# A change to a kernel

A Trainium2 kernel in raw Bass. Each change is traced through the code before it is run; then its result is given, and at the end why.

## The inputs

From the reference program:

~~~python
D_MODEL = 1024
BATCH = 1
SEQ = 256
DEPTH = 2
N_MEM = 256
HEAD_DIM = 64
SWA_HEADS = 8
SWA_KV_HEADS = 2
SWA_GROUP = SWA_HEADS // SWA_KV_HEADS
WINDOW = 128
SB_HEADS = 8
SB_BLOCK = 128
HGRN_HEAD_DIM = 128
HGRN_HEADS = D_MODEL // HGRN_HEAD_DIM
HGRN_CHUNK = 32
XA_HEADS = 4
XA_HEAD_DIM = D_MODEL // XA_HEADS
D_FF = 128 * ((8 * D_MODEL // 3 + 127) // 128)
CONV_WIDTH = 3
ROPE_THETA = 10000.0
EPS = 1e-6
N_EVEN = (DEPTH + 1) // 2
N_ODD = DEPTH // 2
SWA_Q_W = SWA_HEADS * HEAD_DIM
SWA_KV_W = SWA_KV_HEADS * HEAD_DIM
SB_W = SB_HEADS * HEAD_DIM
AB_IN = SWA_Q_W + 2 * SWA_KV_W + 3 * SB_W
AB_OUT = SWA_Q_W + SB_W
N_MIXERS = 2
POOL_WINDOWS = (2, 4, 8, 16)
POOL_GROUPS = len(POOL_WINDOWS)
POOL_GROUP_DIM = D_MODEL // POOL_GROUPS
N_HEADS = 16
N_KV_GROUPS = 4
HEADS_PER_GROUP = N_HEADS // N_KV_GROUPS
HEAD_DIM_2 = D_MODEL // N_HEADS
Q_DIM = N_HEADS * HEAD_DIM_2
KV_DIM = N_KV_GROUPS * HEAD_DIM_2
N_BRANCHES = 3
CMP_STRIDE = 16
CMP_BLOCK = 2 * CMP_STRIDE
def setup_inputs(seed=0):
    out = dict(first_inputs(seed))
    for name, value in second_inputs(seed + 1).items():
        if name != "x":
            out[name + "_2"] = value
    return out
def setup_inputs(seed=0):
    import zlib
    import numpy as np
    out = dict(_drawn_inputs(seed))
    spreads = {}
    factors = {'norm_cross': 8.0,
     'norm_mem': 5.31,
     'swa_q_norm': 5.954,
     'swa_k_norm': 7.579,
     'hgrn_o_norm': 3.441,
     'xa_q_norm': 8.0,
     'xa_k_norm': 7.681,
     'nsa_pe_k_2': 23.017,
     'nsa_pe_v_2': 3.737,
     'swa_sinks': 8.0}
    for name, (base, spread) in spreads.items():
        noise = np.random.default_rng([zlib.crc32(name.encode()), seed]).standard_normal(out[name].shape)
        drawn = base * np.exp(spread * noise) if base else spread * noise
        out[name] = __import__('jax').numpy.asarray(drawn.astype(out[name].dtype))
    for name, factor in factors.items():
        out[name] = (out[name] * factor).astype(out[name].dtype)
    return out
~~~

## The kernel

This version passes the check below. Parts that the changes do not touch are left out, as marked.

~~~python
from contextlib import ExitStack
import concourse.bass as bass
import numpy as np
from concourse import mybir
F32 = mybir.dt.float32
F32R = mybir.dt.float32r
I32 = mybir.dt.int32
U32 = mybir.dt.uint32
ALU = mybir.AluOpType
ACT = mybir.ActivationFunctionType
AX = mybir.AxisListType.X
P = 128
# ... lines 13 to 17 left out
QUARTERS = 4
# ... lines 19 to 61 left out
PHASES, PER_EXPERT, SLOTS = plan()
# ... lines 63 to 68 left out
for _name, _n in [("ident", 128), ("ones", 128), ("ones64", 128), ("rot", 128), ("dup0", 128), ("dup1", 128),
                  ("ge", 128), ("invf", 1), ("eps6", 1), ("eps5", 1), ("cend_cos", 15), ("cend_sin", 15), ("cmp_mask", 30),
# ... lines 71 to 84 left out
def build(nc, stream, x_in, mem_in, pos_in, params, consts, stage_consts, w1_in, out):
    ctx = ExitStack()
    with ctx:
# ... lines 88 to 98 left out
        def sem(name):
            return ctx.enter_context(nc.semaphore(name))
# ... lines 101 to 127 left out
        ps = ctx.enter_context(nc.psum_tensor("ps", [P, 8, 512], F32))
        assert used[0] <= nc.sbuf_base, (used[0], nc.sbuf_base)
        def C(name, a=0, n=None):
            at, size = CONST[name]
            return const[:, at + a:at + (size if n is None else a + n)]
        def R(name, a=0, n=1):
            return par[:, PARAM[name][0] + a:PARAM[name][0] + a + n]
        def W(block, n=1):
            return work[:, block * BLK:(block + n) * BLK]
# ... lines 137 to 153 left out
        dve_step = sem("dve_step")
        act_step = sem("act_step")
# ... lines 156 to 170 left out
        norm_scaled = sem("norm_scaled")
        hi_done = sem("hi_done")
# ... lines 173 to 187 left out
        xa_rstd = sem("xa_rstd")
        rope_rot = sem("rope_rot")
        heads_ready = sem("heads_ready")
        dup_ready = sem("dup_ready")
        dup_copied = sem("dup_copied")
        v_turned = sem("v_turned")
        v_copied = sem("v_copied")
        scores_ready = sem("scores_ready")
        mask_rounded = sem("mask_rounded")
        negmax_ready = sem("negmax_ready")
        exp_done = sem("exp_done")
        probs_ready = sem("probs_ready")
        pt_ready = sem("pt_ready")
        pt_copied = sem("pt_copied")
        pv_done = sem("pv_done")
        o_drained = sem("o_drained")
        z_ready = sem("z_ready")
        z_masked = sem("z_masked")
        soft_ready = sem("soft_ready")
        sb_exp = sem("sb_exp")
        sp_ready = sem("sp_ready")
        cs_ready = sem("cs_ready")
        d_ready = sem("d_ready")
        a_ready = sem("a_ready")
        sb_pv_done = sem("sb_pv_done")
        hg_lb = sem("hg_lb")
        hg_lb_exp = sem("hg_lb_exp")
        hg_lb_ready = sem("hg_lb_ready")
        hg_scan = sem("hg_scan")
        hg_turned = sem("hg_turned")
        hg_kept = sem("hg_kept")
        hg_sig = sem("hg_sig")
        hg_kf = sem("hg_kf")
        hg_log = sem("hg_log")
        hg_d = sem("hg_d")
        hg_e = sem("hg_e")
# ... lines 224 to 229 stand in the diff
        hg_osum = sem("hg_osum")
        hg_orstd = sem("hg_orstd")
        gates_ps = sem("gates_ps")
        gates_ready = sem("gates_ready")
        cmp_dup = sem("cmp_dup")
        cmp_cols = sem("cmp_cols")
        cmp_hidden = sem("cmp_hidden")
        cmp_bias = sem("cmp_bias")
        cmp_silu = sem("cmp_silu")
        cmp_kv = sem("cmp_kv")
        cmp_kv_copied = sem("cmp_kv_copied")
        cmp_rot = sem("cmp_rot")
        cmp_roped = sem("cmp_roped")
        cmp_scores = sem("cmp_scores")
        cmp_shifted = sem("cmp_shifted")
        cmp_exp = sem("cmp_exp")
        cmp_probs = sem("cmp_probs")
        cmp_turned = sem("cmp_turned")
        cmp_ready = sem("cmp_ready")
        nsa_roped = sem("nsa_roped")
        keys_swapped = sem("keys_swapped")
        logits_t = sem("logits_t")
        logits_kept = sem("logits_kept")
        logits_ps = sem("logits_ps")
        top2_diff = sem("top2_diff")
        top2_exp = sem("top2_exp")
        cw_diag = sem("cw_diag")
        cw_ps = sem("cw_ps")
        cw_ready = sem("cw_ready")
        few_tok = sem("few_tok")
        few_turned = sem("few_turned")
        few_act_hi = sem("few_act_hi")
        few_x_hi = sem("few_x_hi")
        picked = sem("picked")
        counts_ps = sem("counts_ps")
# ... lines 265 to 289 left out
            return t[:, 2 * n * P:2 * (n + 1) * P]
        FEW_TOK_ACT = 8 * BLK
        FEW_TAKE = 24 * BLK
        FEW_TOK_HI, FEW_TOK_LO = few_r[:, 0:2048], few_r[:, 4096:6144]
        FEW_Y_HI, FEW_Y_LO = few_r[:, 3072:4096], few_r[:, 8192:9216]
        FEW_GIVE = 40 * BLK
        few_take = lambda e, tt: few_r[:, FEW_TAKE + e * 256 + tt * P:FEW_TAKE + e * 256 + (tt + 1) * P]
        slot_weight = lambda e: small[:, 480 + e:481 + e]
        FEW_GATE = 48 * BLK
        SWA_U, XA_U, NSA_U = 0, (4, 6), 8
        SWA_O, SB_O, XA_O, NSA_O = 0, 4, (8, 10), 12
        PROBS = [Wc(10752, 1024), Wc(11776, 1024), hf[:, 0:1024]]
        MEAN_BANK = (4, 0, 3, 0)
        STATS = (0, 32, 576)
        PT = [probs_t[:, 1024 * i:1024 * (i + 1)] for i in range(2)]
        NSA_SLOTS = (4, 5, 0, 1, 2, 3, 6, 8, 7, 9)
        ROPED = (0, 2, 4, 6, 12, 16)
        ROPE_BANK = (3, 4, 5, 6, 3, 4)
        CMP_LANE = 66
        CMP_COLS = (20 * BLK, 24 * BLK)
        CMP_V = Wc(8192, P)
        CMP_P = Wc(8704, 1024)
        CMP_PT = Wc(9728, 1024)
        HG_D = [hg_d0[:, :], hg_d1[:, :], hf[:, :]]
        HG_ROUNDS = ["diag", 7, 0, 1, 2, 3, 4, 5, 6]
        HG_OUT = [W((2 * s + 8) if s < 4 else (2 * s - 8 if s < 8 else 2 * s), 2) for s in range(16)]
        SCORE_BANK = (0, 6)
        ident = ident_r[:, :].bitcast(F32)
        halves = lambda t, half: t.rearrange("p (n t) -> p n t", t=2 * half)
        hg_tiles = lambda t: t.rearrange("p (h n t) -> p h n t", h=8, n=2)
        HG_A = W(40, 12).rearrange("p (h n t) -> p h n t", h=8, n=3)
        SB_T = [Wc(4608 + 1024 * i, 1024) for i in range(4)]
        SB_Z = [sb_z[:, 1024 * i:1024 * (i + 1)] for i in range(3)] + [W(14, 4)]
        def place(kind, h):
            return (h % 2) * 2 + h // 2
        def sb_bank(u):
# ... lines 326 to 332 stand in the diff
        def xa_bank(pair):
            return 4 + 2 * pair
        def mem_hi(c):
            return alo[:, c * BLK:(c + 1) * BLK]
        def mem_lo(c):
            return alo[:, (8 + c) * BLK:(9 + c) * BLK] if c < 6 else ahi[:, (2 + c) * BLK:(3 + c) * BLK]
        def units(kind):
            if kind == "swa":
                return [(g, qt, 0) for g in range(2) for qt in range(2)]
            if kind == "nsa":
                return [(g, qt, br) for g in range(4) for qt in range(2) for br in range(2)]
            assert False, kind
        def score_scale(kind):
            return 256 ** -0.5 if kind == "xa" else 64 ** -0.5
        def o_bank(kind, o):
            return 4 + o % 2
        def hi_at(g, odd=0):
            return (g + odd * PER_EXPERT) % DEPTH
        def at_least(eng, s, value):
            if not (isinstance(value, int) and value <= 0):
                eng.wait_ge(s, value)
        def source_of(g):
            p = g - PHASES["nsa_in"].g
            if 0 <= p < len(NSA_SLOTS):
                return PHASES["nsa_in"].g + NSA_SLOTS[p]
            for layer in range(2):
                s = g - PHASES[f"kv{layer}"].g
                if 4 <= s < 12:
                    return g + 4 if s < 8 else g - 4
            s = g - PHASES["hg_in"].g
            return g + 4 if 0 <= s < 4 else (g - 4 if 4 <= s < 8 else g)
        def expert_pairs(eng, body):
            with eng.Fori(0, EXPERTS // 2) as pair:
                for odd in range(2):
                    body(pair * 2 + odd, odd)
        def wait_lo(eng, g, e=0):
# ... lines 369 to 423 left out
        @block.scalar
        def _(act):
            chain = [0]
            def link(ins):
                chain[0] += 1
                ins.then_inc(act_step, 1)
                act.wait_ge(act_step, chain[0])
            def split_hi(g, e=0, odd=0):
                act.wait_ge(raw_loaded[g % RAWS], e * (16 * PER_EXPERT // RAWS) + 16 * (g // RAWS + 1))
                if g >= DEPTH:
                    act.wait_ge(slot_used, e * PER_EXPERT + (g - DEPTH + 1))
                nc.scalar.activation(whi[hi_at(g, odd)][:, :], raw[g % RAWS][:, :], ACT.Copy).then_inc(hi_ready, 1)
            def split_phase(name, then=None):
                ph = PHASES[name]
                for s in range(ph.n):
                    split_hi(ph.g + s + DEPTH)
                    if then is not None and s in then:
                        then[s]()
            def load_log_exp():
                act.preload_act_table_set("natural_log_exp_and_others")
            def norm_act(n, count, eps):
                act.wait_ge(sums_ready, n + 1)
                link(nc.scalar.activation(rstd[:, :], ps[:, 7, 0:BLK], ACT.Ln, scale=1.0 / count, bias=eps_ap(eps)))
                nc.scalar.activation(rstd[:, :], rstd[:, :], ACT.Exp, scale=-0.5).then_inc(rstd_ready, 1)
            def round_quarter(c, src):
                nc.scalar.activation(hh[:, c * 512:(c + 1) * 512], src[:, c * 512:(c + 1) * 512], ACT.Copy).then_inc(hi_done, 1)
            def rms_act(n):
                norm_act(n, D, 1e-6)
                for c in range(QUARTERS):
                    act.wait_ge(norm_scaled, QUARTERS * HI_AT[n] + c + 1)
                    round_quarter(c, hf)
            def layer_norm_act(i):
                last = i >= 2
                for c in range(QUARTERS):
                    act.wait_ge(ln_centred, QUARTERS * i + c + 1)
                    nc.scalar.activation(hf[:, c * 512:(c + 1) * 512], x[:, c * 512:(c + 1) * 512], ACT.Square).then_inc(squares_ready, 1)
# ... lines 460 to 466 stand in the diff
                    if c and not last:
                        act.wait_ge(x_ready, QUARTERS * i + c)
                        round_quarter(c - 1, x)
            def eps_ap(eps):
                return C("eps6") if eps == 1e-6 else C("eps5")
            def load_exp():
                act.preload_act_table_set("exp_and_others")
            def exponentials(kind, u, nk, bank):
                act.wait_ge(negmax_ready, u + 1)
                probs, s0, scores = PROBS[u % 3], STATS[u % 3], banks(bank)
                if kind == "swa":
                    nc.scalar.activation(small[:, s0 + 12:s0 + 16], small[:, s0 + 8:s0 + 12], ACT.Exp)
                for h in range(4):
                    ins = nc.scalar.activation(probs[:, h * 256:h * 256 + nk], scores[:, h * 256:h * 256 + nk],
                                               ACT.Exp, scale=score_scale(kind), bias=small[:, s0 + h:s0 + h + 1],
                                               accum_out=small[:, s0 + 4 + h:s0 + 5 + h])
                ins.then_inc(exp_done, 1)
            def softmax_act(kind, u0, between=None):
                if kind != "nsa":
                    load_exp()
                if between is not None:
                    between[-1]()
                us = units(kind)
                for step in range(len(us) + 2):
                    if step < len(us):
                        exponentials(kind, u0 + step, P * key_tiles(kind, us[step][1]), SCORE_BANK[(u0 + step) % 2])
                    if step >= 2:
                        u = u0 + step - 2
                        nk = P * key_tiles(kind, us[step - 2][1])
                        act.wait_ge(pt_ready, u + 1)
                        at_least(act, pv_done, u - 1)
                        nc.scalar.activation(r3(PT[u % 2], 4)[:, :, 0:nk], r3(banks(2), 4)[:, :, 0:nk], ACT.Copy).then_inc(pt_copied, 1)
                    if between is not None and step in between:
                        between[step]()
                if kind != "swa":
                    load_log_exp()
# ... lines 503 to 523 left out
            def xa_act(layer, before):
# ... lines 525 to 535 left out
                def head_rstd_of(n, block, bank, banks_read):
                    act.wait_ge(xa_sums, 3 * layer + n)
                    r = W(block, 2 * banks_read)
                    link(nc.scalar.activation(r, banks(bank, banks_read), ACT.Ln, scale=1.0 / 256, bias=C("eps6")))
                    nc.scalar.activation(r, r, ACT.Exp, scale=-0.5).then_inc(xa_rstd, 1)
# ... lines 541 to 582 left out
            def swa_rstd():
                act.wait_ge(head_sums, 1)
                link(nc.scalar.activation(W(23, 5), banks(3, 3)[:, 0:5 * BLK], ACT.Ln, scale=1.0 / 64, bias=C("eps6")))
                nc.scalar.activation(W(23, 5), W(23, 5), ACT.Exp, scale=-0.5).then_inc(head_rstd, 1)
            split_phase("ab_in", {3: swa_rstd})
            def sb_small(u):
                act.wait_ge(z_masked, u + 1)
                link(nc.scalar.activation(SB_T[u], SB_Z[u], ACT.Abs))
                nc.scalar.activation(SB_T[u], SB_T[u], ACT.Exp, scale=-1.0).then_inc(sb_exp, 1)
            softmax_act("swa", SWA_U, {u - 1: lambda u=u: sb_small(u) for u in range(4)})
            for u in range(4):
                act.wait_ge(sb_exp, u + 1)
                nc.scalar.activation(SB_T[u], SB_T[u], ACT.Ln, bias=1.0).then_inc(soft_ready, 1)
# ... lines 596 to 609 left out
            hg = PHASES["hg_in"]
            def gates_of_f():
                act.wait_ge(banks_drained, hg.e + 4)
                nc.scalar.activation(W(32, 8), W(8, 8), ACT.Sigmoid, scale=-1.0)
                nc.scalar.activation(W(8, 8), W(8, 8), ACT.Sigmoid).then_inc(hg_sig, 1)
            def log_decays():
                load_log_exp()
                act.wait_ge(hg_sig, 1)
                act.wait_ge(hg_lb_ready, 1)
                for h in range(8):
                    ins = nc.scalar.activation(HG_D[0][:, h * BLK:(h + 1) * BLK], W(8 + h), ACT.Ln,
                                               scale=small[:, 440 + h:441 + h], bias=small[:, 432 + h:433 + h])
                ins.then_inc(hg_log, 1)
                act.wait_ge(hg_log, 1)
                nc.scalar.activation(HG_D[1], HG_D[0], ACT.Exp).then_inc(hg_e, 1)
            def decay_factors(k):
                act.wait_ge(hg_d, k - 1)
                d = HG_D[k % 3]
                if HG_ROUNDS[k] == 0:
                    nc.scalar.activation(hg_tiles(d)[:, :, 0, :], hg_tiles(d)[:, :, 0, :], ACT.Exp)
                    nc.scalar.activation(hg_tiles(d)[:, :, 1, :], hg_tiles(W(8, 8))[:, :, 1, :], ACT.Exp).then_inc(hg_e, 1)
                else:
                    nc.scalar.activation(d, d, ACT.Exp).then_inc(hg_e, 1)
            for s in range(hg.n):
                if s >= 8:
                    act.wait_ge(slot_used, hg.g + s + 1)
                    act.wait_ge(banks_drained, hg.e + s)
                    nc.scalar.activation(HG_OUT[s], ps[:, (hg.g + s) % BANKS, :], ACT.Copy).then_inc(banks_drained, 1)
                split_hi(hg.g + s + DEPTH)
                if s == 3:
                    gates_of_f()
                if s == 4:
                    log_decays()
                if s == 9:
                    act.wait_ge(hg_s, 3)
                    nc.scalar.activation(HG_A[:, :, 1, :], r3(banks(4), 8), ACT.Copy).then_inc(hg_a, 1)
                if 6 <= s <= 13 and s != 8:
                    decay_factors(s - 4 if s < 8 else s - 5)
                if 10 <= s <= 13:
                    j = s - 10
                    act.wait_ge(hg_turned, j + 1)
                    nc.scalar.activation(r3(hg_values[:, :], 2)[:, :, j * 256:(j + 1) * 256], r3(ps[:, 3, :], 2), ACT.Copy).then_inc(hg_kept, 1)
# ... lines 652 to 667 stand in the diff
            ffn_act(1, True)
            for g in range(QUARTERS):
                act.wait_ge(acc_drained, QUARTERS + g + 1)
                nc.scalar.activation(pool_sums(1)[:, 2 * g:2 * g + 2, POOL_PAD:POOL_PAD + 1], xb(2 * g, 2).rearrange("p (b t) -> p b t", b=2)[:, :, 0:1],
                                     ACT.Copy).then_inc(pool_first, 1)
            for g in range(QUARTERS):
                act.wait_ge(pool_mixed, g + 1)
                round_quarter(g, hf)
                nc.scalar.activation(x[:, g * 512:(g + 1) * 512], x[:, g * 512:(g + 1) * 512], ACT.Copy, scale=ALPHA).then_inc(pool_scaled, 1)
            split_phase("pool")
            layer_norm_act(0)
            act.dma_start(stage[:, :], stage_consts[STAGE["nsa"]]).then_inc(stage_loaded, 16)
            act.dma_start(Wc(8192, 4480), w1_in).then_inc(w1_loaded, 16)
            ffn_act(2, False)
            layer_norm_act(1)
            def branch_gates():
                act.wait_ge(gates_ps, 1)
                nc.scalar.activation(small[:, 64:160], ps[:, 7, 0:96], ACT.Sigmoid).then_inc(gates_ready, 1)
            def cmp_hidden_silu():
                act.wait_ge(cmp_bias, 1)
                hidden = [ps[:, 7, 128 + 128 * br:192 + 128 * br].rearrange("p (g n) -> p g n", g=4)[:, :, 0:NCMP] for br in range(2)]
                nc.scalar.activation(small[:, 160:220].rearrange("p (g n) -> p g n", g=4), hidden[0], ACT.Silu, bias=small[:, 280:281])
                nc.scalar.activation(CMP_V.rearrange("p (g n) -> p g n", g=4)[:, :, 0:NCMP], hidden[1], ACT.Silu,
                                     bias=small[:, 281:282]).then_inc(cmp_silu, 1)
                load_exp()
            def cmp_exponentials():
                act.wait_ge(cmp_shifted, 1)
                rows = CMP_P.rearrange("p (a c) -> p a c", c=32)[:, :, 0:NCMP]
                nc.scalar.activation(rows, rows, ACT.Exp).then_inc(cmp_exp, 1)
            def cmp_probs_kept():
                act.wait_ge(cmp_turned, 1)
                nc.scalar.activation(CMP_PT, banks(5), ACT.Copy).then_inc(cmp_ready, 1)
            split_phase("nsa_in", {2: branch_gates, 4: cmp_hidden_silu, 7: cmp_exponentials, 8: cmp_probs_kept})
            act.wait_ge(v_turned, 10)
            nc.scalar.activation(W(24, 2), ps[:, 4, :], ACT.Copy)
            act.wait_ge(v_turned, 11)
# ... lines 704 to 714 left out
            def few_keep_y(e):
                act.wait_ge(slot_used, e * PER_EXPERT + (FIRST + PER_EXPERT))
                at_least(act, spread_out, e * 2)
                nc.scalar.activation(FEW_Y_HI, banks(3), ACT.Identity, scale=slot_weight(e)).then_inc(y_hi, 1)
# ... lines 719 to 765 left out
        def _(pe):
# ... lines 767 to 771 left out
            def keep_warm(bank, n):
                for _ in range(n):
                    mm(ps[:, bank, 0:BLK], zero[:, :], zero[:, :].unsqueeze(1).to_broadcast([P, 2, P]), start=True, stop=True)
            def proj_slot(ph, s, e=0, h=None, odd=0, idle=0, norm=None, first=0, src=None):
# ... lines 776 to 780 left out
                if norm is not None:
                    keep_warm(bank, 6)
                    pe.wait_ge(rstd_ready, norm + 1)
                keep_warm(bank, idle)
# ... lines 785 to 830 left out
            def sums_pe(src, bank, wait):
                for b in range(NB):
                    if b % 2 == 0:
                        wait(b // 2)
                    last = mm(ps[:, bank, 0:BLK], C("ones"), src[:, b * BLK:(b + 1) * BLK], start=(b == 0), stop=(b == NB - 1))
# ... lines 836 to 838 left out
            def layer_norm_pe(i, wait, idle):
                sums_pe(x, MEAN_BANK[i], wait).then_inc(mean_ready, 1)
                keep_warm(7, idle)
# ... lines 842 to 919 left out
            def xa_pe(layer, h):
                kv, u0 = PHASES[f"kv{layer}"], XA_U[layer]
                mem = lambda c: (mem_hi(c), mem_lo(c))
                def head_sums_of(src, heads, bank):
                    for n in heads:
                        for b in range(2):
                            last = mm(ps[:, bank + n // 2, (n % 2) * 256:(n % 2 + 1) * 256], C("ones"),
# ... lines 927 to 996 left out
            def swa_sums():
                pe.wait_ge(head_sq, 1)
                for b in range(5):
                    last = mm(ps[:, 3 + b // 2, (b % 2) * 256:(b % 2 + 1) * 256], C("ones64"), W(18 + b), start=True, stop=True)
                last.then_inc(head_sums, 1)
            def swa_half_turns():
                pe.wait_ge(rope_in, 1)
                for b in range(5):
                    last = mm(ps[:, 3 + b // 2, (b % 2) * 256:(b % 2 + 1) * 256], C("rot"), W(b), start=True, stop=True)
                last.then_inc(rope_rot, 1)
            def swa_key_copies():
                pe.wait_ge(heads_ready, 1)
                for g in range(2):
                    last = mm(ps[:, 3, g * 256:(g + 1) * 256], C(f"dup{g}"), W(4), start=True, stop=True)
# ... lines 1011 to 1037 left out
            keep_warm(7, 8)
            for u in range(4):
# ... lines 1040 to 1042 left out
                for h in range(2):
                    lo_t, hi_t = sp_t[:, h * 512:h * 512 + 256], sp_t[:, h * 512 + 256:h * 512 + 512]
                    mm(ps[:, bank + h, 0:256], C("ge"), lo_t, start=True, stop=False)
                    mm(ps[:, bank + h, 0:256], C("ones"), hi_t, start=False, stop=True)
                    last = mm(ps[:, bank + h, 256:512], C("ge"), hi_t, start=True, stop=True)
                last.then_inc(cs_ready, 1)
            pe.wait_ge(o_drained, 4)
            for u in range(4):
                keep_warm(7, 8 if u == 0 else 4)
# ... lines 1052 to 1057 left out
                                  PT[u % 2][:, h * 512 + kt * 256:h * 512 + (kt + 1) * 256], start=(kt == 0), stop=(kt == 1))
                last.then_inc(sb_pv_done, 1)
            proj_pe("ab_out", 2, {1: lambda: norm_pe(1)})
            xa_pe(0, 3)
            norm_pe(3)
            ffn_pe(0, 6, norm=3, idle=18)
            norm_pe(4)
            hg = PHASES["hg_in"]
            def hg_turn_values(j):
                pe.wait_ge(banks_drained, hg.e + 9 + j)
                at_least(pe, hg_kept, j)
                for tt in range(2):
                    for b in range(2):
                        last = turn(ps[:, 3, (tt * 2 + b) * P:(tt * 2 + b + 1) * P], W(16 + 2 * j + b)[:, tt * P:(tt + 1) * P])
                last.then_inc(hg_turned, 1)
            def hg_scores(k):
                lv, d = HG_ROUNDS[k], HG_D[k % 3]
                pairs = [(0, 1)] if lv == 0 else [(0, 0), (1, 1)]
                if k == 0:
                    pe.wait_ge(hg_kf, 1)
                    pe.wait_ge(banks_drained, hg.e + 8)
                else:
                    pe.wait_ge(hg_x, k)
                    pe.wait_ge(hg_a, k)
                for h in range(8):
                    for n, (ks, qs) in enumerate(pairs):
                        keys = W(32 + h) if lv in ("diag", 7) else d[:, h * BLK:(h + 1) * BLK]
                        queries = W(h) if lv == "diag" else d[:, h * BLK:(h + 1) * BLK]
                        col = h * len(pairs) + n
                        last = mm(ps[:, 4 + col // 4, (col % 4) * P:(col % 4 + 1) * P], keys[:, ks * P:(ks + 1) * P],
                                  queries[:, qs * P:(qs + 1) * P], start=True, stop=True)
                last.then_inc(hg_s, 1)
            def after_hg_slot(s):
                hg_scores(s - 7)
                if 9 <= s <= 12:
                    hg_turn_values(s - 9)
# ... lines 1094 to 1118 stand in the diff
            ffn_pe(1, 12, norm=7, idle=18)
            keep_warm(7, 24)
            ph = PHASES["pool"]
            wait_lo(pe, ph.g)
            hi, lo = whi[hi_at(ph.g)], wlo[ph.g % RAWS]
            pe.wait_ge(banks_drained, ph.e)
            for g in range(4):
                keep_warm(7, 0 if g else 20)
                pe.wait_ge(h_ready, QUARTERS * 12 + g + 1)
                for b in range(2):
                    for c in range(2):
                        w = slice(((g * 2 + b) * 2 + c) * P, ((g * 2 + b) * 2 + c + 1) * P)
                        m = slice((2 * g + c) * BLK, (2 * g + c + 1) * BLK)
                        last = split_mm(ps[:, g, b * BLK:(b + 1) * BLK], hi[:, w], lo[:, w], hh[:, m], hl[:, m],
                                        c == 0, c == 1)
                last.then_inc(pool_ps if g < 3 else slot_used, 1)
            layer_norm_pe(0, lambda c: pe.wait_ge(pool_added, c + 1) if c < 3 else pe.wait_ge(banks_drained, ph.e + 1), 12)
            ffn_pe(2, 14, norm=8, idle=22)
            layer_norm_pe(1, lambda c: pe.wait_ge(acc_drained, QUARTERS * 2 + c + 1), 12)
            e_nsa = PHASES["nsa_in"].e
            def branch_gates():
                pe.wait_ge(w1_loaded, 16)
                for tt in range(2):
                    for c in range(NB):
                        last = mm(ps[:, 7, tt * 48:(tt + 1) * 48], x[:, c * BLK + tt * P:c * BLK + (tt + 1) * P],
                                  Wc(12288 + c * 48, 48), start=(c == 0), stop=(c == NB - 1))
                last.then_inc(gates_ps, 1)
            def group_copies():
                pe.wait_ge(banks_drained, e_nsa + 2)
                for br in range(2):
                    for g in range(4):
                        last = mm(ps[:, 3 + g // 2 + 2 * br, (g % 2) * 256:(g % 2 + 1) * 256], C(f"dup{g % 2}"),
                                  W(8 + 2 * br + g // 2), start=True, stop=True)
                last.then_inc(cmp_dup, 1)
            def half_turn(n, p):
                pe.wait_ge(banks_drained, e_nsa + p + 1)
                if n >= 4:
                    pe.wait_ge(nsa_roped, n - 3)
                for b in range(2):
                    last = mm(ps[:, ROPE_BANK[n], b * 256:(b + 1) * 256], C("rot"), W(ROPED[n] + b), start=True, stop=True)
# ... lines 1159 to 1174 left out
            def compressed_half_turn():
                half_turn(3, 5)
                pe.wait_ge(cmp_kv_copied, 1)
                mm(ps[:, 7, 352:412], C("rot"), small[:, 288:348], start=True, stop=True).then_inc(cmp_rot, 1)
# ... lines 1179 to 1226 left out
            keep_warm(7, 24)
# ... lines 1228 to 1231 left out
            keep_warm(7, 4)
# ... lines 1233 to 1240 left out
            keep_warm(7, 14)
            pe.wait_ge(picked, 1)
            ind = small[:, 608:624]
            mm(ps[:, 1, 0:16], C("ge"), ind, start=True, stop=True)
            mm(ps[:, 1, 0:8], C("ones"), ind[:, 8:16], start=False, stop=True, skip_group_check=True)
            mm(ps[:, 1, 16:24], C("ones"), ind[:, 0:8], start=True, stop=False)
            last = mm(ps[:, 1, 16:24], C("ones"), ind[:, 8:16], start=False, stop=True)
            last.then_inc(counts_ps, 1)
            keep_warm(7, 14)
# ... lines 1250 to 1358 left out
            with pe.Else():
                pe.wait_ge(x_tokens, 1)
                pe.wait_ge(cw_diag, 1)
                for n in range(4):
                    last = mm(ps[:, n, :], C("ones"), Wc(n * 512, 512), start=True, stop=True)
# ... lines 1364 to 1393 left out
            keep_warm(7, 8)
            layer_norm_pe(3, lambda c: pe.wait_ge(acc_drained, QUARTERS * 3 + c + 1), 12)
        @block.vector
        def _(dve):
            chain, order = [0], [dve_step]
            V = nc.vector
            def step(ins):
                chain[0] = chain[0] + 1
                ins.then_inc(order[0], 1)
            def sync():
                dve.wait_ge(order[0], chain[0])
# ... lines 1405 to 1443 left out
            def staged(*stages):
                done = {}
                for t in range(QUARTERS + len(stages) - 1):
                    for j, stage_of in enumerate(stages):
                        c = t - j
                        if 0 <= c < QUARTERS:
                            if j:
                                dve.wait_ge(order[0], done[j - 1, c])
                            stage_of(c)
                            done[j, c] = chain[0]
            def to_hi(src):
                return lambda c: step(V.tensor_copy(q4(hh, c), q4(src, c)))
            def to_lo(src):
                return lambda c: V.tensor_tensor(q4(hl, c), q4(src, c), q4(hh, c).bitcast(F32), ALU.subtract).then_inc(h_ready, 1)
            def split_h(src):
                staged(to_hi(src), to_lo(src))
            def low_quarter(c, src):
                to_lo(src)(c)
            def rms_norm(n, src, gain, at):
                dve.wait_ge(rstd_ready, n + 1)
                for c in range(QUARTERS + 1):
                    if c < QUARTERS:
# ... lines 1466 to 1468 left out
                        ins.then_inc(norm_scaled, 1)
                    if c:
                        dve.wait_ge(hi_done, QUARTERS * HI_AT[n] + c)
                        low_quarter(c - 1, hf)
            def layer_norm(i, g_at, last=False):
# ... lines 1474 to 1480 left out
                for c in range(QUARTERS + 2):
                    if c < QUARTERS:
# ... lines 1483 to 1485 left out
                        ins.then_inc(norm_scaled, 1)
                    if c >= 2 and not last:
                        dve.wait_ge(hi_done, QUARTERS * HI_AT[f"ln{i}"] + c - 1)
                        low_quarter(c - 2, x)
# ... lines 1490 to 1594 left out
            def xa(layer, before):
                mem, kv, u0 = W(24, 8), PHASES[f"kv{layer}"], XA_U[layer]
                out = PHASES[before]
                def mem_halves():
# ... lines 1599 to 1603 left out
                    staged(mem_to_hi, mem_to_lo)
# ... lines 1605 to 1669 left out
            V.tensor_copy(ident_r[:, :], C("ident")).then_inc(zero_ready, 1)
# ... lines 1671 to 1676 left out
            link(V.tensor_scalar(ang, ang, C("invf"), None, ALU.mult))
# ... lines 1678 to 1751 left out
            hg = PHASES["hg_in"]
# ... lines 1753 to 1762 left out
                V.tensor_tensor_scan(W(8, 8), hf[:, :], HG_D[0], 0.0, ALU.mult, ALU.add).then_inc(hg_scan, 1)
            def decays(k):
                lv, d = HG_ROUNDS[k], HG_D[k % 3]
                dve.wait_ge(hg_scan, 1)
                dve.wait_ge(hg_e, 1)
                if k >= 4:
                    dve.wait_ge(hg_s, k - 2)
                if lv == 0:
                    V.tensor_tensor(hg_tiles(d)[:, :, 0, :], hg_tiles(b)[:, :, 0, P - 1:P].to_broadcast([P, 8, P]),
                                    hg_tiles(b)[:, :, 0, :], ALU.subtract).then_inc(hg_d, 1)
                else:
                    half = P >> lv
                    middle = halves(b, half)[:, :, half - 1:half].to_broadcast([P, NB * BLK // (2 * half), half])
                    step(V.tensor_tensor(halves(d, half)[:, :, 0:half], middle, halves(b, half)[:, :, 0:half], ALU.subtract))
                    V.tensor_tensor(halves(d, half)[:, :, half:2 * half], halves(b, half)[:, :, half:2 * half], middle,
                                    ALU.subtract).then_inc(hg_d, 1)
            def weigh(k):
                lv, d = HG_ROUNDS[k], HG_D[k % 3]
                half = P >> lv if lv else P
                dve.wait_ge(hg_e, k)
                if lv == 7:
                    dve.wait_ge(banks_drained, hg.e + 8)
                else:
                    step(V.tensor_tensor(halves(d, half)[:, :, 0:half], halves(d, half)[:, :, 0:half], halves(key, half)[:, :, 0:half],
                                         ALU.mult))
                V.tensor_tensor(halves(d, half)[:, :, half:2 * half], halves(d, half)[:, :, half:2 * half],
                                halves(q, half)[:, :, half:2 * half], ALU.mult).then_inc(hg_x, 1)
            def keep(k):
                lv = HG_ROUNDS[k]
                if lv == 0:
                    return
                at = 0 if lv == "diag" else lv
                dve.wait_ge(hg_s, k + 1)
                at_least(dve, hg_a, k)
                mask = stage[:, at * P:(at + 1) * P].bitcast(I32)
                for tt in range(2):
# ... lines 1799 to 1805 stand in the diff
                if s < 8:
                    drain(hg, s, lambda bank, s: V.tensor_copy(HG_OUT[s], ps[:, bank, :]))
                if s == 4:
                    hg_keys()
                if s == 5:
                    scan_decays()
                if 7 <= s <= 14:
                    weigh(s - 6)
                if s == 8:
                    dve.wait_ge(stage_loaded, 32)
                    sync()
                if s >= 8:
                    keep(s - 8)
                if s in (6, 7):
                    decays(s - 4)
                if 9 <= s <= 13:
                    decays(s - 5)
            keep(8)
            def gated(c):
                dve.wait_ge(hg_osq, c + 1)
                step(V.scalar_tensor_tensor(out=W(16 + 2 * c, 2), in0=ps[:, c, :], scalar=R("o_norm"), in1=W(24 + 2 * c, 2),
# ... lines 1827 to 1838 stand in the diff
            pad = POOL_PAD
            sums = [pool_sums(i) for i in range(2)]
            for i in range(2):
                step(V.memset(sums[i][:, :, 0:pad], 0.0))
            dve.wait_ge(stage_loaded, 48)
            xp = x[:, :].rearrange("p (b t) -> p b t", b=NB)
            own = lambda t, g: t[:, 2 * g:2 * g + 2]
            def double(n):
                def stage_of(g):
                    if n == 0:
                        step(V.tensor_tensor(own(sums[1], g)[:, :, pad + 1:], own(xp, g)[:, :, 1:], own(xp, g)[:, :, 0:BLK - 1], ALU.add))
                    elif n <= g:
                        old, new = own(sums[n % 2], g), own(sums[(n + 1) % 2], g)
                        if n == 1:
                            dve.wait_ge(pool_first, g + 1)
                        step(V.tensor_tensor(new[:, :, pad:], old[:, :, pad:], old[:, :, pad - (1 << n):pad + BLK - (1 << n)], ALU.add))
                return stage_of
            def shorter(g):
                head = own(sums[(g + 1) % 2], g)[:, :, pad:pad + 16]
                if g == 0:
                    dve.wait_ge(pool_first, 1)
                step(V.scalar_tensor_tensor(out=head, in0=head, scalar=float(2 << g), in1=stage[:, g * BLK:g * BLK + 16].unsqueeze(1).to_broadcast([P, 2, 16]),
                                            op0=ALU.mult, op1=ALU.mult))
            def mixed(g):
                V.scalar_tensor_tensor(out=r3(q4(hf, g), 2), in0=own(sums[(g + 1) % 2], g)[:, :, pad:], scalar=1.0 / (2 << g), in1=own(xp, g),
                                       op0=ALU.mult, op1=ALU.subtract).then_inc(pool_mixed, 1)
            def low(g):
                dve.wait_ge(hi_done, QUARTERS * HI_AT["pool"] + g + 1)
                low_quarter(g, hf)
            staged(double(0), double(1), double(2), double(3), shorter, mixed, low)
            for g in range(4):
                if g < 3:
                    dve.wait_ge(pool_ps, g + 1)
                else:
                    dve.wait_ge(slot_used, PHASES["pool"].g + 1)
                dve.wait_ge(pool_scaled, g + 1)
# ... lines 1875 to 1910 left out
            def cmp_rope():
                dve.wait_ge(cmp_rot, 1)
                dve.wait_ge(cmp_kv_copied, 1)
                rope(small[:, 288:348], ps[:, 7, 352:412], 4, C("cend_cos"), C("cend_sin"), small[:, 348:408]).then_inc(cmp_roped, 1)
            def cmp_softmax():
# ... lines 1916 to 1918 left out
                for n in range(4):
                    qt, odd = n // 2, n % 2
                    step(V.scalar_tensor_tensor(out=rows[:, 8 * n:8 * n + 8, :],
                                                in0=ps[:, 6 + odd, qt * 120:(qt + 1) * 120].rearrange("p (a n) -> p a n", n=NCMP),
                                                scalar=64 ** -0.5, in1=C("cmp_mask", qt * 15, 15).unsqueeze(1).to_broadcast([P, 8, NCMP]),
# ... lines 1924 to 1931 left out
                for n in range(4):
# ... lines 1933 to 1935 left out
                    step(V.scalar_tensor_tensor(out=coef, in0=coef, scalar=C("cmp_any", qt, 1), in1=gates[:, :, :, odd, 0],
# ... lines 1937 to 1987 left out
            for tt in range(2):
                link(V.tensor_scalar(small[:, 576 + 8 * tt:584 + 8 * tt], C("iota8"), small[:, 480 + 8 * tt:481 + 8 * tt],
                                     small[:, 506 + tt:507 + tt], ALU.is_equal, ALU.mult))
                link(V.tensor_scalar(small[:, 592 + 8 * tt:600 + 8 * tt], C("iota8"), small[:, 481 + 8 * tt:482 + 8 * tt],
# ... lines 1992 to 2002 left out
            with dve.If(few_flag(dve)):
                def take_of(n):
                    place_at = 448 + (n % 2) * 8 + n // 2
                    return V.tensor_scalar(few_take(n // 2, n % 2), C("places"), small[:, place_at:place_at + 1], None, ALU.is_equal)
# ... lines 2007 to 2086 left out
            with dve.Else():
# ... lines 2088 to 2103 left out
                c0 = chain[0]
                with dve.Fori(0, EXPERTS) as e:
                    for part in range(2):
                        gu = PHASES[f"moe_gu{part}"]
                        for s in range(gu.n):
                            j = part * HALF + s
                            bank, f = pair_bank(j), Wc(2048 + 256 * (j % 4), 256)
                            chain[0] = e * (4 * HALF) + (c0 + 2 * j)
# ... lines 2112 to 2121 left out
            chain[0], order[0] = 0, last_step
# ... lines 2123 to 2147 left out
def _constants():
# ... lines 2149 to 2158 left out
    c = {
        "ident": np.eye(P), "ones": np.ones((P, P)), "ones64": (i[:, None] // 64 == i[None] // 64), "rot": rot,
        "dup0": i[:, None] == (i[None] % 64), "dup1": i[:, None] == 64 + (i[None] % 64),
        "ge": i[:, None] >= i[None], "invf": lane, "eps6": np.full((P, 1), 1e-6), "eps5": np.full((P, 1), 1e-5),
# ... lines 2163 to 2230 left out
~~~

## The check

Each version is built for the chip and then run in the instruction-level simulator with its race detector on. The run must end, and the outputs must be finite and agree with the reference within bounds. A version can fail by a data race, a semaphore race, a deadlock, NaN or inf, wrong values, a read of memory that it has not written, or a refusal by the build. The simulator fills memory that was never written with NaN and refuses most reads of bytes that still belong to an earlier tile.

## Change 1, to the kernel above

~~~diff
--- before.py
+++ after.py
@@ -224,6 +224,8 @@
         hg_x = sem("hg_x")
         hg_s = sem("hg_s")
         hg_a = sem("hg_a")
+        hg_first_half = sem("hg_first_half")
+        hg_ln = sem("hg_ln")
         hg_o = sem("hg_o")
         hg_osq = sem("hg_osq")
         hg_gate = sem("hg_gate")
@@ -326,7 +328,7 @@
             return 2 + 2 * (u % 2)
         def key_tiles(kind, qt):
             return 1 if kind != "xa" and qt == 0 else 2
-        HI_AT = {0: 0, 2: 1, 3: 2, 4: 3, 6: 4, 7: 5, "pool": 6, "ln0": 7, "ln1": 8}
+        HI_AT = {0: 0, 2: 1, 3: 2, 4: 3, "hg": 4, 6: 5, 7: 6, "pool": 7, "ln0": 8, "ln1": 9}
         POOL_PAD = 16
         def pool_sums(i):
             return Wc(4352 * i, NB * (POOL_PAD + BLK)).rearrange("p (b t) -> p b t", b=NB)
@@ -460,7 +462,7 @@
                 norm_act(8 + i, D, 1e-5)
                 for c in range(QUARTERS + 1):
                     if c < QUARTERS:
-                        act.wait_ge(norm_scaled, QUARTERS * (6 + i) + c + 1)
+                        act.wait_ge(norm_scaled, QUARTERS * (7 + i) + c + 1)
                         for b in (2 * c, 2 * c + 1):
                             ins = nc.scalar.activation(xb(b), xb(b), ACT.Identity, bias=R("ln_b", 8 * i + b))
                         ins.then_inc(x_ready, 1)
@@ -652,16 +654,34 @@
             act.wait_ge(banks_drained, hg.e + hg.n)
             nc.scalar.activation(W(24, 8), W(24, 8), ACT.Silu).then_inc(hg_gate, 1)
             load_log_exp()
-            for c in range(QUARTERS):
+            def out_squares(c):
                 act.wait_ge(hg_o, c + 1)
                 nc.scalar.activation(hf[:, c * 512:(c + 1) * 512], ps[:, c, :], ACT.Square).then_inc(hg_osq, 1)
-            for c in range(QUARTERS):
+            def out_log(c):
                 act.wait_ge(hg_osum, c + 1)
-                chain[0] += 1
-                nc.scalar.activation(W(8 + 2 * c, 2), ps[:, 4 + c, :], ACT.Ln, scale=1.0 / 128, bias=C("eps6")).then_inc(act_step, 1)
-            for c in range(QUARTERS):
-                act.wait_ge(act_step, chain[0] - 3 + c)
+                nc.scalar.activation(W(8 + 2 * c, 2), ps[:, 4 + c, :], ACT.Ln, scale=1.0 / 128, bias=C("eps6")).then_inc(hg_ln, 1)
+            def out_rstd(c):
+                act.wait_ge(hg_ln, c + 1)
                 nc.scalar.activation(W(8 + 2 * c, 2), W(8 + 2 * c, 2), ACT.Exp, scale=-0.5).then_inc(hg_orstd, 1)
+            def out_round(c):
+                act.wait_ge(norm_scaled, QUARTERS * HI_AT["hg"] + c + 1)
+                round_quarter(c, W(16, 8))
+            out_squares(0)
+            out_squares(1)
+            out_log(0)
+            out_squares(2)
+            out_rstd(0)
+            out_log(1)
+            out_squares(3)
+            out_rstd(1)
+            out_log(2)
+            out_round(0)
+            out_rstd(2)
+            out_log(3)
+            out_round(1)
+            out_rstd(3)
+            out_round(2)
+            out_round(3)
             act.dma_start(stage[:, :], stage_consts[STAGE["pool"]]).then_inc(stage_loaded, 16)
             xa_act(1, "hg_out")
             rms_act(7)
@@ -1094,25 +1114,30 @@
             proj_pe("hg_in", 7, idle=18, norm=4, then={s: lambda s=s: after_hg_slot(s) for s in range(7, hg.n)})
             pe.wait_ge(banks_drained, hg.e + hg.n)
             keep_warm(0, 10)
-            pe.wait_ge(hg_a, len(HG_ROUNDS))
+            pe.wait_ge(hg_first_half, 1)
+            pe.wait_ge(hg_a, len(HG_ROUNDS) - 1)
             pe.wait_ge(hg_kept, 4)
             A = lambda h, n: Wc(10240 + h * 384 + n * P, P)
             V = lambda h, t: hg_values[:, t * 1024 + h * P:t * 1024 + (h + 1) * P]
-            for h in range(8):
-                o = lambda t: ps[:, h // 2, (h % 2) * 256 + t * P:(h % 2) * 256 + (t + 1) * P]
-                mm(o(0), V(h, 0), A(h, 0), start=True, stop=True)
-                mm(o(1), V(h, 0), A(h, 1), start=True, stop=False)
-                last = mm(o(1), V(h, 1), A(h, 2), start=False, stop=True)
-                if h % 2 == 1:
-                    last.then_inc(hg_o, 1)
-            for c in range(QUARTERS):
+            o = lambda h, t: ps[:, h // 2, (h % 2) * 256 + t * P:(h % 2) * 256 + (t + 1) * P]
+            def out_sums(c):
                 pe.wait_ge(hg_osq, c + 1)
                 for h in range(2):
                     last = mm(ps[:, 4 + c, h * 256:(h + 1) * 256], C("ones"), hf[:, c * 512 + h * 256:c * 512 + (h + 1) * 256],
                               start=True, stop=True)
                 last.then_inc(hg_osum, 1)
-            pe.wait_ge(hg_orstd, QUARTERS)
-            keep_warm(7, 16)
+            for h in range(8):
+                mm(o(h, 0), V(h, 0), A(h, 0), start=True, stop=True)
+            pe.wait_ge(hg_a, len(HG_ROUNDS))
+            for c in range(QUARTERS):
+                for h in (2 * c, 2 * c + 1):
+                    mm(o(h, 1), V(h, 0), A(h, 1), start=True, stop=False)
+                    last = mm(o(h, 1), V(h, 1), A(h, 2), start=False, stop=True)
+                last.then_inc(hg_o, 1)
+                if c:
+                    out_sums(c - 1)
+            out_sums(3)
+            keep_warm(3, 4)
             proj_pe("hg_out", 8, then={1: lambda: norm_pe(5)})
             xa_pe(1, 9)
             norm_pe(7)
@@ -1799,7 +1824,10 @@
                     ins = V.copy_predicated(HG_A[:, :, 2 * tt, :], mask.unsqueeze(1).to_broadcast([P, 8, P]),
                                             hg_tiles(banks(4, 4))[:, :, tt, :])
                     if tt == 0:
-                        step(ins)
+                        if k == len(HG_ROUNDS) - 1:
+                            ins.then_inc(hg_first_half, 1)
+                        else:
+                            step(ins)
                 ins.then_inc(hg_a, 1)
             for s in range(hg.n):
                 split_lo(hg.g + s + AHEAD)
@@ -1827,12 +1855,25 @@
                                             op0=ALU.mult, op1=ALU.mult))
             def normed(c):
                 dve.wait_ge(hg_orstd, c + 1)
-                step(V.tensor_tensor(W(16 + 2 * c, 2), W(16 + 2 * c, 2), W(8 + 2 * c, 2), ALU.mult))
+                V.tensor_tensor(W(16 + 2 * c, 2), W(16 + 2 * c, 2), W(8 + 2 * c, 2), ALU.mult).then_inc(norm_scaled, 1)
+            def out_low(c):
+                dve.wait_ge(hi_done, QUARTERS * HI_AT["hg"] + c + 1)
+                low_quarter(c, W(16, 8))
             dve.wait_ge(hg_gate, 1)
-            for c in range(QUARTERS):
-                gated(c)
+            gated(0)
+            gated(1)
+            gated(2)
             sync()
-            staged(normed, to_hi(W(16, 8)), to_lo(W(16, 8)))
+            normed(0)
+            gated(3)
+            sync()
+            normed(1)
+            out_low(0)
+            normed(2)
+            out_low(1)
+            normed(3)
+            out_low(2)
+            out_low(3)
             xa(1, "hg_out")
             rms_norm(7, x, "norm_ffn", 8)
             conv_ffn(1, 1, 1.0)
~~~

### Trace

1. The hunks in order.
   - Semaphores: `hg_first_half` and `hg_ln` are added.
   - `HI_AT`: "hg" takes 4, and the later entries move up by one.
   - `layer_norm_act`: the `norm_scaled` base goes from 6+i to 7+i.
   - ACT output stage: `out_squares`, `out_log`, `out_rstd` and `out_round` are interleaved by quarter. They touch `hf`, banks 0-7, W(8..15), W(16..23) and `hh`.
   - PE: the first-half matmuls are hoisted before `hg_a` 9, and `out_sums` is interleaved. The wait on `hg_orstd` goes, and `keep_warm(7, 16)` becomes `keep_warm(3, 4)`.
   - DVE `keep(8)`: tt=0 increments `hg_first_half` instead of stepping.
   - DVE output stage: `normed` increments `norm_scaled`, `out_low` waits on `hi_done`, and `staged` is gone.

2. Do the counts of `norm_scaled` still match? Groups of four come from norms 0, 2, 3, 4, now hg, then 6, 7, then the layer norms. The hg group covers 17..20, and `out_round(0)` waits for 4*4+0+1 = 17. Norm 6 waits from 21 and norm 7 from 25. The pool adds nothing here, so ln0 starts at 4*7 = 28 and waits for 29; i=3 starts at 40. The pool's own jump exists only in `hi_done`, so the two semaphores are counted separately.

3. `hi_done` comes from `round_quarter`. The groups are 0, 2, 3, 4, hg, 6, 7, pool, ln0, ln1, numbered 0..9 exactly as `HI_AT` lists them. `out_low(3)` waits for 16+3+1 = 20. `h_ready` keeps four increments from `to_lo`, so the pool's `QUARTERS * 12` is unchanged.

4. Can PE read A(h, 0) too early? A(h, 0) is `Wc(10240 + h * 384, P)`, which is index 0 of `HG_A = W(40, 12)`, since 40*256 = 10240. Round 8 writes index 0 with tt=0 and increments `hg_first_half`; PE waits for 1. Rounds 0 to 7 are covered by `hg_a` 8, because every DVE `keep(k)` waits for `hg_a` k, so 8 cannot be reached out of turn. The tt=1 copy then writes index 2 and reads banks 4-7, while PE reads index 0 and writes banks 0-3. These are disjoint words and banks. Indices 1 and 2 are read only after `pe.wait_ge(hg_a, len(HG_ROUNDS))`, which is 9.

5. Does the new matmul order break accumulation? In bank 0, o(0,0) and o(1,0) are complete single matmuls. Then o(0,1) starts with V(0,0) and adds V(0,1), and o(1,1) does the same. The Trainium skill's page on PSUM says that `first_mm` clears written bits over the bank, not the data. No group is open when another starts, so o(h,0) keeps its data and each second matmul finds its own bits set. The same holds for h=6,7 in bank 3.

6. Does the three-engine order close into a cycle?
   - PE issues o for c=0 (`hg_o` 1), c=1 (2), sums 0 (needs `hg_osq` 1), c=2 (3), sums 1, c=3 (4), sums 2, sums 3.
   - ACT does squares 0 and 1, then log 0 (needs `hg_osum` 1), and squares 2 needs `hg_o` 3, which PE reaches without a further square. Log 1 needs `hg_osum` 2, and squares 3 needs `hg_o` 4, issued after sums 1.
   - DVE does `gated` 0, 1, 2 (`hg_osq` 3) and `normed(0)` (`hg_orstd` 1). ACT meets `out_round(0)` after squares 3 and log 2, so it waits only for `normed(0)`.
   - `gated(3)` needs `hg_osq` 4, already made. `normed(1)` needs `hg_orstd` 2, made before `out_round(0)`. `out_low(0)` needs `out_round(0)`, and `normed(2)` needs `hg_orstd` 3, made before `out_round(1)`. `out_low(1)` needs `out_round(1)`, which needs only `normed(1)`. The tail repeats this.
   
   There is no cycle.

7. Are the same-engine reads after writes held? `out_rstd(c)` waits for `hg_ln` c+1 before it reads W(8+2c,2). `normed(0)` follows a `sync()` covering gated 0, 1, 2; `normed(3)` follows one covering `gated(3)`. `out_low(c)` reads W(16+2c,2) after `hi_done`, whose ACT copy waited for `norm_scaled` from `normed(c)`. `hh` was last read by the hg_in projection, and ACT passed `banks_drained` at `hg.e + hg.n` before rounding.

8. Is `hf` free for the squares? `HG_D[2]` is `hf`, read by PE in round 8 (8 % 3 = 2). ACT writes `hf` only after `hg_o` 1, and PE issues that after `hg_a` 9, which follows `hg_s` 9. That closes it.

9. Banks 0-3 hold o, and their readers are two: ACT's `out_squares(c)` on `ps[:, c, :]`, and DVE's `gated(c)` with `in0=ps[:, c, :]`. For one c the two readers are ordered, since `gated(c)` begins with `dve.wait_ge(hg_osq, c + 1)`. The next writer of bank 3 on PE is the new `keep_warm(3, 4)`. It runs `mm(ps[:, bank, 0:BLK], zero[:, :], ...)` four times, so it writes zeros over `ps[:, 3, 0:256]`, which is head 6 of quarter 3.

10. What orders `keep_warm(3, 4)` after `gated(3)`? The last PE wait before it is in `out_sums(3)`: `pe.wait_ge(hg_osq, 4)`. That semaphore is incremented by ACT's square and shows that ACT has finished reading bank 3. It says nothing about DVE, which waits for the same value 4 before it starts reading. No wait for a DVE event after `gated(3)` stands between `out_sums(3)` and the warm-up. The removed `pe.wait_ge(hg_orstd, QUARTERS)` was an ACT event as well, but the old warm-up went to bank 7, last read by `out_log(3)`, which `hg_orstd` 4 did cover.

11. By timing, with `hg_osq` at 4, PE has two 256-column matmuls to issue before the zeros. DVE must still pass `sync()`, then `hg_orstd` 1 and `normed(0)`, before it starts `gated(3)` on 512 columns. The two accesses are unordered on every schedule. They may overlap in one bank and quadrant, which the Trainium skill's PSUM page gives as a `PSUM_COLLISION`. If the zeros land first, head 6 is also gated from zeros while its norm came from the right squares, giving wrong values.

12. Remaining place: without the `hg_orstd` wait, the first hg_out slot could reach a bank in 4-7 before `out_log(3)` reads bank 7. The bank numbers and the slot's entry waits are in lines left out, so nothing is concluded there.

13. Ranking: the counts, the accumulation order, the early first half and the cross-engine schedule all close. The fault is PE's write of `ps[:, 3, 0:256]` against DVE's read of `ps[:, 3, :]` in `gated(3)`, with no semaphore path from the read to the write. A race detector should meet it before any output comparison, so a data race is the forecast, with wrong values only a consequence behind it.

Verdict before the run: it fails with a data race (chance of passing: 4 in 100).

### Result

The version failed with a data race.

~~~text
PsumBankConflict: PSUM bank conflict (core 0): PE WRITE(ps) and the earlier DVE READ(ps) both use PSUM bank 3, partitions 0-31, and nothing orders them: the earlier instruction is DVE instruction #598 and engine PE is only synchronized with DVE instructions through #593.
Prior Instruction I-26676 : DVE TensorScalarPtr wait:S[hg_osq]>=4 out=[dt.float32@work_79_set+5632:[[13312, 128], [1, 512]]] in=[dt.float32@ps_set+1536:[[4096, 128], [1, 512]], dt.float32@par_73_set+74:[[811, 128], [1, 1]], dt.float32@work_79_set+7680:[[13312, 128], [1, 512]]] op0=AluOpType.mult reverse0=False op1=AluOpType.mult reverse1=False apply_transpose=False is_tensor_scalar_addr=False is_scalar_tensor_tensor=True is_tensor_tensor_scan=False negate_second_output=False  update:S[dve_step]++1
Current Instruction I-9541 :  PE Matmult out=[dt.float32@ps_set+1536:[[4096, 128], [1, 256]]] in=[dt.float32r@zero_75_set:[[128, 128], [0, 2], [1, 128]], dt.float32r@zero_75_set:[[128, 128], [1, 128]]] start_tensor_calc=True stop_tensor_calc=True tile_size=(128, 128) tile_position=(0, 0) 
~~~

## Trying a fix

Step 10 found it: PE I-9541 is `keep_warm(3, 4)`, and DVE #598 is `gated(3)`, reading bank 3 after `hg_osq` 4. PE knows DVE only through #593. Bank 4 serves: its last reader, `out_log(0)`, finished before `out_squares(3)` raised `hg_osq` to 4.

~~~diff
--- before.py
+++ after.py
@@ -1138,5 +1138,5 @@
                     out_sums(c - 1)
             out_sums(3)
-            keep_warm(3, 4)
+            keep_warm(4, 4)
             proj_pe("hg_out", 8, then={1: lambda: norm_pe(5)})
             xa_pe(1, 9)
~~~

`out_rstd(0)` makes ACT wait for `hg_ln` 1 before `out_squares(3)`, so PE's wait for `hg_osq` 4 covers the read of bank 4. DVE's reads of bank 4 in `keep(8)` are covered by `hg_a` 9. No count or space changes. The remaining risk is the first `hg_out` slot: its left-out waits likely include `h_ready`, which would place it after `gated(3)`, but another hidden conflict there is possible. Chance of passing: 88 in 100.

The patched version passed the check.

The pass confirms that moving the warm-up to bank 4 cures the conflict; the patched version was not run on a chip. It adds no wait and gives up no part of the change. The forecast's waits of the first `hg_out` slot are a guess at left-out lines. The warm-up could also stay in bank 3 behind a PE wait for `norm_scaled` 18, since `normed(1)` follows `gated(3)`.

## Why change 1 failed

Two engines that use one PSUM bank and quadrant need an order between them, and an order with one reader does not by itself cover another; the Trainium skill's PSUM page gives the rule for the two engines. Before the change the warm-up used bank 7, behind `hg_orstd` 4. A chip would be exposed too: that page says the hardware does not arbitrate and colliding reads mostly return wrong data. Zeros landing first would also spoil head 6.

The trace in hindsight. The forecast was right. Steps 9 and 10 decided it, with the exact pair and the missing DVE wait.

One false reason is in step 4: "every DVE `keep(k)` waits for `hg_a` k". `keep(2)` has `lv == 0` and returns before any wait; ACT makes that `hg_a` increment after `hg_s` 3. The order still holds, because `hg_scores(2)` first waits for `hg_a` 2. The conclusion on the early first half therefore stands.

Step 11 also gives a false timing reason: "DVE must still pass `sync()`, then `hg_orstd` 1 and `normed(0)`". ACT issues `out_rstd(0)` before `out_squares(3)`, so when `hg_osq` reaches 4 DVE may already be past `normed(0)` and waiting only for that value. The missing order does not depend on this timing, so the verdict stands.

Step 12 rested on left-out lines. In the printed lines the patched version has no `hg_orstd` wait there on PE either, and the simulator accepted its first hg_out slots. The same pass found no fault in the counts of steps 2 and 3 or the schedule of step 6.

To carry over. When a matmul, a dummy one included, moves to another PSUM bank or a wait before it is removed, list every read and write of that bank and quadrant by another engine, and find what orders each one before or after the matmul. One PE wait may cover several accesses. A semaphore that also releases one of the readers does not show that this reader has finished.
